# A change to a kernel

A Trainium2 kernel in raw Bass. Each change is traced through the code before it is run; then its result is given, and at the end why.

## The inputs

From the reference program:

~~~python
D_MODEL = 1024
BATCH = 1
SEQ = 512
DEPTH = 2
DEC_BATCH = 8
DEC_SEQ = 1
PAST_LEN = 2048
PAGE_SIZE = 128
N_A = DEPTH // 2
N_B = DEPTH - N_A
PLE_DIM = 256
EPS = 1e-6
GLA_HEADS = 4
GLA_DK = D_MODEL // 2
GLA_DV = D_MODEL
GLA_HK = GLA_DK // GLA_HEADS
GLA_HV = GLA_DV // GLA_HEADS
GATE_RANK = 16
GATE_NORM = 16.0
CHUNK = 64
GLA_IN = 2 * GLA_DK + 2 * GLA_DV + GATE_RANK
SB_HEADS = 16
SB_HD = D_MODEL // SB_HEADS
SB_WIDTH = SB_HEADS * SB_HD
Q_BLOCK = 128
SB_BIAS_INIT = -8.0
kernel_name = 'yoco_gla_stickbreaking_step'
_drawn_inputs = setup_inputs
def setup_inputs(seed: int = 0) -> dict:
    key = jax.random.key(seed)
    ks = jax.random.split(key, 24)
    n_pages = PAST_LEN // PAGE_SIZE
    n_pool = (DEC_BATCH * n_pages * 5) // 4
    def nrm(k, shape, scale=1.0):
        return jax.random.normal(k, shape, jnp.float32) * scale
    perm = jax.random.permutation(ks[5], n_pool)[:DEC_BATCH * n_pages]
    page_table = perm.reshape(DEC_BATCH, n_pages).astype(jnp.int32)
    return {
        'x_prompt': nrm(ks[0], (BATCH, SEQ, D_MODEL)),
        'x_sample': nrm(ks[1], (DEC_BATCH, DEC_SEQ, D_MODEL)),
        'state_gla': nrm(ks[2], (N_A, DEC_BATCH, GLA_HEADS, GLA_HK, GLA_HV), 0.3),
        'cache_k': nrm(ks[3], (n_pool, PAGE_SIZE, SB_HEADS, SB_HD)),
        'cache_v': nrm(ks[4], (n_pool, PAGE_SIZE, SB_HEADS, SB_HD)),
        'page_table': page_table,
        'p_prompt': nrm(ks[6], (DEPTH, BATCH, SEQ, PLE_DIM)),
        'p_sample': nrm(ks[7], (DEPTH, DEC_BATCH, DEC_SEQ, PLE_DIM)),
        'g_pre': 1.0 + nrm(ks[8], (DEPTH, D_MODEL), 0.05),
        'w_ple_gate': nrm(ks[9], (DEPTH, D_MODEL, D_MODEL), D_MODEL ** -0.5),
        'w_ple_up': nrm(ks[10], (DEPTH, PLE_DIM, D_MODEL), 0.5 * PLE_DIM ** -0.5),
        'g_ple': 1.0 + nrm(ks[11], (DEPTH, D_MODEL), 0.05),
        'gla_w_in': nrm(ks[12], (N_A, D_MODEL, GLA_IN), D_MODEL ** -0.5),
        'gla_w_gk2': nrm(ks[13], (N_A, GATE_RANK, GLA_DK), GATE_RANK ** -0.5),
        'gla_b_gk': nrm(ks[14], (N_A, GLA_DK), 0.1),
        'gla_g_out': 1.0 + nrm(ks[15], (N_A, GLA_HV), 0.05),
        'gla_w_out': nrm(ks[16], (N_A, GLA_DV, D_MODEL), 0.5 * GLA_DV ** -0.5),
        'g_kv': 1.0 + nrm(ks[17], (D_MODEL,), 0.05),
        'w_kv': nrm(ks[18], (D_MODEL, 2 * SB_WIDTH), D_MODEL ** -0.5),
        'sb_w_in': nrm(ks[19], (N_B, D_MODEL, 2 * SB_WIDTH), D_MODEL ** -0.5),
        'sb_bias': SB_BIAS_INIT + nrm(ks[22], (N_B, SB_HEADS), 0.3),
        'sb_w_out': nrm(ks[20], (N_B, SB_WIDTH, D_MODEL), 0.5 * SB_WIDTH ** -0.5),
        'g_final': 1.0 + nrm(ks[21], (D_MODEL,), 0.05),
    }
def setup_inputs(seed=0):
    import zlib
    import numpy as np
    out = dict(_drawn_inputs(seed))
    spreads = {}
    factors = {'cache_k': 8.0,
     'cache_v': 7.744,
     'g_ple': 8.0,
     'gla_g_out': 4.168,
     'sb_w_in': 8.0,
     'sb_bias': 8.0,
     'sb_w_out': 7.562}
    for name, (base, spread) in spreads.items():
        noise = np.random.default_rng([zlib.crc32(name.encode()), seed]).standard_normal(out[name].shape)
        drawn = base * np.exp(spread * noise) if base else spread * noise
        out[name] = __import__('jax').numpy.asarray(drawn.astype(out[name].dtype))
    for name, factor in factors.items():
        out[name] = (out[name] * factor).astype(out[name].dtype)
    return out
~~~

## The kernel

This version passes the check below. Parts that the changes do not touch are left out, as marked.

~~~python
import concourse.bass as bass
from concourse import mybir
from contextlib import ExitStack
F32 = mybir.dt.float32
F32R = mybir.dt.float32r
BF16 = mybir.dt.bfloat16
I32 = mybir.dt.int32
ALU = mybir.AluOpType
ACT = mybir.ActivationFunctionType
AX = mybir.AxisListType
P = 128
D = 1024
KT = D // P
NP_TOK = 512
NS = 8
T = NP_TOK + NS
H2 = T // 2
TB = NP_TOK // P
# ... lines 19 to 25 left out
SH, HD = 16, 64
NPG = 16
# ... lines 28 to 53 left out
NSB = len(S_BLOCKS)
# ... lines 55 to 64 left out
assert _n == NPAGES
FEW = PAGES_THROUGH[PHASES["up0"][0] - 1]
SLOT_OF = [i % 8 if i < S_WIDE else (i - S_WIDE) % 4 for i in range(NSB)]
# ... lines 68 to 73 left out
QUAD = 4
PAIR_BUF, PAIR_TURN = {}, {}
for _p in range(1, NJOBS // 2):
# ... lines 77 to 79 left out
    PAIR_TURN[_p] = sum(b == PAIR_BUF[_p] for b in PAIR_BUF.values())
ZW = NPG * P + SH
ZBANKS = ((1, 256, (1,)), (0, 512, (0, 2)), (2, 512, (3,)))
ZB = {0: (0, 0), 2: (0, P), 1: (1, 0), 3: (2, 0)}
PSEG = {0: 0, 2: 128, 1: 512, 3: 768}
SEG = {0: 0, 2: 129, 1: 514, 3: 771}
NZ = P * (1 + 2 + 3 + 4)
AB = {0: (3, 0), 1: (4, 0), 3: (4, 384), 2: (1, 256)}
AO = {0: 0, 1: 512, 3: 896, 2: 1024}
# ... lines 89 to 115 left out
QUADS = NPAGES // QUAD
PER_SAMPLE = NPG // QUAD
class Steps:
    def __init__(self, engine, sem):
        self.engine, self.sem, self.n = engine, sem, 0
# ... lines 121 to 128 left out
def build(nc, x_prompt, x_sample, state_gla, cache_k, cache_v, page_table, p_prompt, p_sample,
# ... lines 130 to 132 left out
    with ExitStack() as ctx:
        top = [(nc.sbuf_base + 63) // 64 * 64]
        def at(name, shape, dt, offset):
            return nc.alloc_sbuf_tensor_at(name, shape, dt, offset=offset)
        def size(shape, dt=F32):
            n = 2 if dt == BF16 else 4
            for s in shape[1:]:
                n *= s
            return (n + 63) // 64 * 64
        def new(name, shape, dt=F32):
            t = at(name, shape, dt, top[0])
            top[0] += size(shape, dt)
            assert top[0] <= nc.sbuf_usable_end, (name, top[0] - nc.sbuf_usable_end)
            return t
        hT = new("hT", [P, KT, T])
# ... lines 148 to 153 left out
        work = new("work", [P, 4, T])
        sqacc = new("sqacc", [P, T])
        rstd = new("rstd", [P, T])
# ... lines 157 to 171 left out
        ssq, srt, srstd = new("ssq", [P, 4]), new("srt", [P, 4]), new("srstd", [P, 4])
        off_ring = top[0]
        slot = [new(f"slot{i}", [P, D]) for i in range(4)]
        off_zq = top[0]
        zs = new("zs", [P, ZW])
        zall = at("zall", [P, NPG, P], F32, off_zq)
        qb = new("qb", [P, 2, D])
        offA = top[0]
        xa_hi, xa_lo = new("xa_hi", [P, KT, T], F32R), new("xa_lo", [P, KT, T], F32R)
        off_phase = top[0]
        top[0] = off_zq
        xs = new("xs", [P, HV])
        hsA, hsB = new("hsA", [P, SV, P]), new("hsB", [P, SV, P])
        qkS = new("qkS", [P, HV])
        vS = new("vS", [P, HV])
        qmask = new("qmask", [P, GH, NS, SW])
        gS, ogS, sgS, upS = (new(n, [P, HV]) for n in ("gS", "ogS", "sgS", "upS"))
        psS = new("psS", [SW, PLE])
        pTs = new("pTs", [P, 2, SW])
        fold = new("fold", [P, P])
        m8 = new("m8", [P, NS])
        mb = new("mb", [P, NS, SW])
        lrS = new("lrS", [SW, RANK])
        lrT = new("lrT", [RANK, SW])
        assert top[0] <= offA, top[0] - offA
        kmask = work[:, 2:4, :].rearrange("p a b -> p (a b)")[:, 0:NS * P].rearrange("p (b n) -> p b n", b=NS)
        top[0] = off_phase
        offB = off_phase
        qT = new("qT", [P, GH, NP_TOK])
        kT = new("kT", [P, GH, NP_TOK])
        gkT = new("gkT", [P, GH, NP_TOK])
        off_s0 = top[0]
        vtok = new("vtok", [P, TB, D])
        dec = new("dec", [P, GH, NCH])
        top[0] = off_s0 + size([P, TB, D]) + size([P, P])
        gT = new("gT", [P, KT, NP_TOK])
        off_small = top[0]
        chmask = new("chmask", [P, NP_TOK])
        attmask = new("attmask", [P, P])
        w2 = new("w2", [RANK, GH * HK])
        off_gla = top[0]
        kdtok = new("kdtok", [P, 2, TB, P])
        attT = new("attT", [P, 2, NP_TOK])
        off_states = top[0]
        states = new("states", [P, NCH, HV])
        gE, gD = ([at(f"{n}{i}", [P, NP_TOK], F32, off_states + (2 * i + e) * size([P, NP_TOK])) for i in range(2)]
                  for e, n in enumerate(("gE", "gD")))
        end_gla = top[0]
        xin = at("xin", [P, TB, D], F32, off_phase)
        vrows = at("vrows", [NVEC, P], F32, off_s0)
        s0 = at("s0", [P, NS * GH, HV], F32, off_s0)
        assert off_s0 + size([P, NS * GH, HV]) <= off_small
        up0T = [at(f"up0T{i}", [P, 4, NP_TOK], F32, o) for i, o in enumerate((off_phase + 2 * size([P, KT, T]), off_small))]
        oP = offA + size([P, KT, T])
        pin0 = at("pin0", [P, TB, PLE], F32, oP)
        pT_hi, pT_lo = (at(n, [P, 2, NP_TOK], F32R, oP + size([P, TB, PLE]) + i * size([P, 2, NP_TOK]))
                        for i, n in enumerate(("pT_hi", "pT_lo")))
        xn = {1: at("xn1", [P, KT, T], F32, offB), 2: at("xn2", [P, KT, T], F32, offA), 3: at("xn3", [P, KT, T], F32, oP)}
        xb_hi, xb_lo = (at(n, [P, KT, T], F32R, offB + i * size([P, KT, T])) for i, n in enumerate(("xb_hi", "xb_lo")))
        top[0] = offA
        q1T = new("q1T", [P, KT, NP_TOK])
        K1T = new("K1T", [P, KT, T])
        assert top[0] <= off_phase
        top[0] = offB + 2 * size([P, KT, T])
        g1T = new("g1T", [P, KT, T])
        off_V1 = top[0]
        V1 = new("V1", [P, TB, D])
        assert end_gla <= nc.sbuf_usable_end
        off_slots = nc.sbuf_usable_end // 64 * 64 - 4 * D * 4
        assert off_slots >= off_gla and off_slots + D * 4 >= top[0]
        slot += [at(f"slot{4 + i}", [P, D], F32, off_slots + (1 + i) % 4 * D * 4) for i in range(4)]
        up1T = at("up1T", [P, KT, T], F32, off_V1)
        pT1_hi, pT1_lo = (at(n, [P, 2, T], F32R, oP + i * size([P, 2, T])) for i, n in enumerate(("pT1_hi", "pT1_lo")))
        pin1 = at("pin1", [P, TB, PLE], F32, offA)
        ps1 = at("ps1", [NS, PLE], F32, offA + size([P, TB, PLE]))
        ystage = at("ystage", [P, TB, D], F32, offB)
        ysrow = at("ysrow", [NS, D], F32, offB + size([P, TB, D]))
        bmask, ob = qb[:, 0, :], qb[:, 1, :]
        ssig = at("ssig", [P, PAST], F32, off_zq + size([P, ZW]))
        scum = at("scum", [P, PAST + 1], F32, off_V1)
# ... lines 252 to 258 stand in the diff
        sA = {name: bank[b][:, 0:HV] for name, b in S_BANK.items()}
        sB, sC = bank[3], bank[2]
        def chunk_bank(c):
            return bank[6 + c % 2][:, (c // 2 % 2) * HV:(c // 2 % 2 + 1) * HV]
        sems = {}
        def S(name):
            if name not in sems:
                sems[name] = ctx.enter_context(nc.semaphore(name))
            return sems[name]
        block = ctx.enter_context(nc.Block())
        def weight_pair_source(p):
            name = phase_of(2 * p)
            o = (2 * p - PHASES[name][0]) * P
            w, c0 = {"q": (gla_w_in[0], 0), "k": (gla_w_in[0], 512), "v": (gla_w_in[0], 1024),
                     "g": (gla_w_in[0], 2048), "wo0": (gla_w_out[0], 0), "ple0": (w_ple_gate[0], 0),
                     "q1": (sb_w_in[0], 0), "g1": (sb_w_in[0], D), "K": (w_kv, 0), "V": (w_kv, D),
                     "wo1": (sb_w_out[0], 0), "ple1": (w_ple_gate[1], 0)}[name]
            return w.rearrange("(k p) n -> p k n", p=P)[:, :, c0 + o:c0 + o + 2 * P]
        def raw_pair(p):
            name = phase_of(2 * p)
            return w_raw[:, p % 2, :].rearrange("p (k n) -> p k n", k=2 if name[:2] == "up" else KT)
        def whole_view(j):
            return w_unsplit[PAIR_BUF[j // 2]].rearrange("p (k n) -> p k n", k=KT)[:, :, P * (j % 2):P * (j % 2 + 1)]
        def pair_buffer(p):
            return w_unsplit[PAIR_BUF[p]].rearrange("p (k n) -> p k n", k=KT)
        def split_views(j):
            k = 2 if phase_of(j)[:2] == "up" else KT
            n = 1024 // k
            return (raw_pair(j // 2)[:, :, n * (j % 2):n * (j % 2) + n],
                    w_hi[j % 2][:].rearrange("p (k n) -> p k n", k=k),
                    w_lo[j % 2][:].rearrange("p (k n) -> p k n", k=k))
        def tokens_of(x_set):
            return T if x_set >= 3 else NP_TOK
        def x_parts(n):
            hi, lo = (xa_hi, xa_lo) if X_SETS[n // KT] == "A" else (xb_hi, xb_lo)
            t = tokens_of(n // KT)
            return hi[:, n % KT, 0:t], lo[:, n % KT, 0:t]
        def x_order(n):
            return X_SPLIT.index(n // KT) * KT + n % KT
        def x_whole(n):
            return xn[n // KT][:, n % KT, 0:tokens_of(n // KT)]
        def x_gain(n):
            g0 = X_GAIN[n // KT]
            if g0 is None:
                return None
            c = g0 + (n % 2 if g0 == GOUT else n % KT)
            return gcol[:, c:c + 1]
        def last_tile(name):
            j0, n, _ = PHASES[name]
            return tiles_through(j0 + n - 1)
        def halves(ap):
            return ap.rearrange("p (t n) -> p t n", t=2)
        def by_feature(ap):
            return ap.rearrange("p (v g t) -> p v g t", v=SV, g=GH)
        assert max(map(query_job, range(NS))) < PHASES["g1"][0]
        @block.sync
        def _(sp):
            for r0, n, v in ((0, 16, g_pre), (16, 16, g_ple), (32, 8, g_kv), (GFINAL, 8, g_final),
                             (GOUT, 2, gla_g_out), (BGK, 4, gla_b_gk)):
                flat = v if len(v.shape) == 1 else v.rearrange("a b -> (a b)")
                sp.dma_start(vrows[r0:r0 + n, :], flat.rearrange("(r c) -> r c", c=P)).then_inc(S("vec_in"), 16)
            sp.dma_start(biasrow[0:1, 0:SH], sb_bias).then_inc(S("bias_in"), 16)
            sp.wait_ge(S("s_zero"), 2)
            for g in range(GH):
                sp.dma_start(xs[SW * g:SW * g + NS, :], x_sample[:, 0, g * HV:(g + 1) * HV]).then_inc(S("xs_in"), 16)
            sp.dma_start(psS[0:NS, :], p_sample[0, :, 0, :]).then_inc(S("xs_in"), 16)
            def slot_free(e):
                before = SLOT_LAST[e]
                if before is None:
                    return
                if before < NSB:
                    sp.wait_ge(S("s_used"), before + 1)
                elif before < NSB + NPAGES:
                    sp.wait_ge(S("k_used"), before - NSB + 1)
                else:
                    sp.wait_ge(S("v_used"), (before - NSB - NPAGES) // QUAD + 1)
            def load_block(i):
                name, k = S_BLOCKS[i]
                w, c0 = {"qk": (gla_w_in[0], 0), "v": (gla_w_in[0], 1024), "g": (gla_w_in[0], 2048), "wo": (gla_w_out[0], 0),
                         "up": (w_ple_up[0], 0), "ple": (w_ple_gate[0], 0), "q1": (sb_w_in[0], 0)}[name]
                slot_free(i)
                sp.dma_start(slot[SLOT_OF[i]][:], w[k * P:(k + 1) * P, c0:c0 + D]).then_inc(S(f"slot_in{SLOT_OF[i]}"), 16)
# ... lines 341 to 377 left out
        def _(pool):
# ... lines 379 to 436 left out
            part = bmask.rearrange("p (h d) -> p h d", d=HD)
            own.then(nc.gpsimd.affine_select(out=part, in_=part, compare_op=ALU.not_equal, fill=1.0, base=0,
                                             pattern=[[1, SH], [0, HD]], channel_multiplier=-1))
            own.then(nc.gpsimd.affine_select(out=part, in_=part, compare_op=ALU.not_equal, fill=1.0, base=32,
                                             pattern=[[1, SH], [0, HD]], channel_multiplier=-1))
            own.then(nc.gpsimd.affine_select(out=part, in_=part, compare_op=ALU.not_equal, fill=1.0, base=64,
                                             pattern=[[1, SH], [0, HD]], channel_multiplier=-1))
            nc.gpsimd.affine_select(out=part, in_=part, compare_op=ALU.not_equal, fill=1.0, base=96,
                                    pattern=[[1, SH], [0, HD]], channel_multiplier=-1).then_inc(S("bmask"), 1)
# ... lines 446 to 448 left out
        def _(act):
# ... lines 450 to 575 left out
            def v_rows(u):
# ... lines 577 to 579 left out
                nc.scalar.copy(vtok[:, :, u * P:(u + 1) * P], bank[4].rearrange("p (b n) -> p b n", b=TB)).then_inc(S("v_out"), 1)
# ... lines 581 to 683 left out
            def kv_tile(t):
                u = t % 8
                dst = V1[:, :, u * P:(u + 1) * P]
# ... lines 687 to 691 left out
                nc.scalar.copy(dst, bank[4].rearrange("p (b n) -> p b n", b=TB))
# ... lines 693 to 699 left out
                if t % 4 == 3:
                    out = (k_sample if t < 8 else v_sample)[:, 0].rearrange("b h d -> b (h d)")
                    c0 = (u - 3) * P
                    act.dma_start(out[:, c0:c0 + 512], sqacc[0:NS, 0:512]).then_inc(S("kv_ss"), 16)
                if t == 15:
                    act.dma_start(v_prompt[0].rearrange("(b p) h d -> p b (h d)", p=P), V1[:, :, :]).then_inc(S("v_st"), 16)
            def sample_sigmoids(g):
                act.wait_ge(S("z_t"), g + 1)
                c = slice(g * 512, (g + 1) * 512)
                nc.scalar.activation(scum[:, c], bank[6 + g % 2], ACT.Sigmoid, bias=nbiascol[:], scale=-HD ** -0.5)
                nc.scalar.activation(ssig[:, c], bank[6 + g % 2], ACT.Sigmoid, bias=biascol[:],
                                     scale=HD ** -0.5).then_inc(S("s1_sig"), 1)
# ... lines 712 to 714 left out
            def head_sigmoids(h):
                if h >= 2:
                    act.wait_ge(S("at_t"), h - 1)
                for e, (bk, cols, blocks) in enumerate(ZBANKS):
                    act.wait_ge(S("z_p"), h * len(ZBANKS) + e + 1)
                    for q in blocks:
                        c0, n = ZB[q][1], (q + 1) * P
                        nc.scalar.activation(pcum[h % 2][:, SEG[q]:SEG[q] + n], bank[bk][:, c0:c0 + n], ACT.Sigmoid,
                                             bias=nbiasbc[:, h:h + 1], scale=-HD ** -0.5)
                    p0 = PSEG[blocks[0]]
                    nc.scalar.activation(psig[h % 2][:, p0:p0 + cols], bank[bk][:, 0:cols], ACT.Sigmoid,
                                         bias=biasbc[:, h:h + 1], scale=HD ** -0.5).then_inc(S("sig_p"), 1)
# ... lines 727 to 753 left out
            for c in range(2):
                act.wait_ge(S("pt"), 3 + c)
                nc.scalar.copy(pT1_hi[:, c, 0:NP_TOK], bank[4 + c])
                nc.scalar.copy(pT1_hi[:, c, NP_TOK:T], bank[(3, 6)[c]][:, 0:NS]).then_inc(S("pt_hi"), 1)
            act.wait_ge(S("v_used"), NPAGES // QUAD)
# ... lines 759 to 780 left out
            for k in range(KT):
                act.wait_ge(S("yt_t"), k + 1)
                nc.scalar.copy(ystage[:, :, k * P:(k + 1) * P], bank[4 + k % 2].rearrange("p (b n) -> p b n", b=TB))
                nc.scalar.copy(ysrow[:, k * P:(k + 1) * P], bank[6 + k % 2][0:NS, 0:P]).then_inc(S("y_out"), 1)
        @block.vector
        def _(dve):
# ... lines 787 to 811 left out
            def recip(i):
                dve.wait_ge(S("r_sqrt"), i + 1)
                t = NP_TOK if i < 2 else T
# ... lines 815 to 915 left out
            nc.vector.tensor_copy(hT[:, :, NP_TOK:T].rearrange("p (g v) t -> p v g t", v=SV),
                                  by_feature(sB[:, 0:HV])[:, :, :, 0:NS]).then_inc(S("s_h"), 1)
            s_recip(3)
            def score_pages(job, part=0, parts=1):
                pages = pages_at(job - 1)
                for n in pages[len(pages) * part // parts:len(pages) * (part + 1) // parts]:
                    at, b = slot[SLOT_OF[NSB + n]][:], n // NPG
                    if on_pool(n):
                        dve.wait_ge(S("k_mul_pool"), pool_pages(n + 1))
                    else:
                        dve.wait_ge(S("qb_in"), b + 1)
                        dve.wait_ge(S(f"slot_in{SLOT_OF[NSB + n]}"), 16 * SLOT_TURN[NSB + n])
                        own.then(nc.vector.tensor_tensor(at, at, qb[:, b % 2, :], ALU.mult))
                    nc.vector.tensor_reduce(zall[:, n % NPG, b * SH:(b + 1) * SH], at.rearrange("p (h d) -> p h d", d=HD),
# ... lines 930 to 985 left out
            attm = attmask[:].bitcast(I32).unsqueeze(1).to_broadcast([P, TB, P])
            dve.wait_ge(S("att_zero"), 1)
            for u in range(8):
# ... lines 989 to 995 left out
                if u % 2 == 0:
                    dve.wait_ge(S("att_mm"), h + 1)
                    nc.vector.copy_predicated(attT[:, h % 2, :].rearrange("p (b n) -> p b n", b=TB), attm,
                                              bank[5].rearrange("p (b n) -> p b n", b=TB)).then_inc(S("att_out"), 1)
# ... lines 1000 to 1029 left out
            def add_gated(j, u, up, n):
                t = T if wide(j) else NP_TOK
# ... lines 1032 to 1034 left out
                    score_pages(j, 0, 2)
                dve.wait_ge(S("sigm"), n + 1)
                own.then(nc.vector.tensor_tensor(g, g, up, ALU.mult))
                nc.vector.tensor_tensor(hT[:, u, 0:t], hT[:, u, 0:t], g, ALU.add).then_inc(S("h_new"), 1)
            for u in range(8):
                j = PHASES["wo0"][0] + u
                add_residual(j, u)
                score_pages(j)
            for u in range(8):
                j = PHASES["ple0"][0] + u
                if u == 0:
                    recip(1)
                add_gated(j, u, up0T[u // 4][:, u % 4, :], 8 + u)
                score_pages(j, 1, 2)
            for u in range(8):
                j = PHASES["q1"][0] + u
                if u == 0:
                    recip(2)
                normed(j, q1T[:, u, :])
                score_pages(j)
            def sample_rows(b):
                dve.wait_ge(S("v_used"), (b + 1) * PER_SAMPLE)
                if b == 0:
                    dve.wait_ge(S("bmask"), 1)
                nc.vector.tensor_tensor(ob.rearrange("p (t n) -> p t n", t=2), pp[3][:, :, :],
                                        bmask.rearrange("p (t n) -> p t n", t=2), ALU.mult).then_inc(S("ob"), 1)
            def sample_gate(b):
                dve.wait_ge(S("sf_mm"), b + 1)
                nc.vector.tensor_tensor(g1T[:, :, NP_TOK + b], g1T[:, :, NP_TOK + b], bank[6][:, 0:KT],
                                        ALU.mult).then_inc(S("so1_used"), 1)
            score_pages(PHASES["g1"][0])
            for i in range(24):
                u = i % 8
                j = PHASES["g1"][0] + i
                if 8 <= i < 23:
                    split_lo(j + 1)
                quad = i - 8
                done = quad // PER_SAMPLE - 1 if quad > 0 and quad % PER_SAMPLE == 0 else None
                if done is not None:
                    sample_rows(done)
                if i < 8:
                    normed(j, g1T[:, u, :])
                    if i >= 4:
                        x_lo(4 * KT + 2 * i - 8, hT[:, 2 * i - 8, :])
                        x_lo(4 * KT + 2 * i - 7, hT[:, 2 * i - 7, :])
                    dve.wait_ge(S("sigm"), 16 + u + 1)
                    nc.vector.tensor_tensor(g1T[:, u, :], g1T[:, u, :], work[:, 2 + u % 2, :], ALU.mult).then_inc(S("silu"), 1)
                elif i < 16:
                    normed(j, K1T[:, u, :])
                else:
                    if u >= 2:
                        dve.wait_ge(S("kv_t"), 8 + u - 1)
                    normed(j, work[:, 2 + u % 2, :])
                if i == 7:
                    split_lo(j + 1)
                if done is not None:
                    sample_gate(done)
                if i == 3:
                    nc.vector.memset(scum[:, PAST:PAST + 1], 1.0)
                    dve.wait_ge(S("s1_sig"), 4)
                    own.then(nc.vector.tensor_tensor_scan(scum[:, PAST - 1::-1], scum[:, PAST - 1::-1],
                                                          ones[:, 0:1].to_broadcast([P, PAST]), 1.0, ALU.mult, ALU.mult))
                    nc.vector.tensor_tensor(ssig[:], ssig[:], scum[:, 1:PAST + 1], ALU.mult).then_inc(S("a_s"), 1)
            for i in range(2):
                for q in range(TB):
                    c = SEG[q] + (q + 1) * P
                    own.did(nc.vector.memset(pcum[i][:, c:c + 1], 1.0))
            def head_products(h):
                A, C = psig[h % 2], pcum[h % 2]
                for e, (_, _, blocks) in enumerate(ZBANKS):
                    dve.wait_ge(S("sig_p"), h * len(ZBANKS) + e + 1)
                    for q in blocks:
                        n, s = (q + 1) * P, SEG[q]
                        rev = C[:, s + n - 1:s - 1:-1] if s else C[:, n - 1::-1]
                        own.did(nc.vector.tensor_tensor_scan(rev, rev, ones[:, 0:1].to_broadcast([P, n]), 1.0,
                                                             ALU.mult, ALU.mult))
                own.wait()
                for q in range(TB):
                    n, s = (q + 1) * P, SEG[q]
                    a = A[:, PSEG[q]:PSEG[q] + n]
# ... lines 1115 to 1128 stand in the diff
                quad = 16 + h
                if quad % PER_SAMPLE == 0:
                    sample_rows(quad // PER_SAMPLE - 1)
                if h % 2 == 0 and h:
                    gate_pair(h // 2 - 1)
                head_weights(h)
                if quad % PER_SAMPLE == 0:
                    sample_gate(quad // PER_SAMPLE - 1)
                if h + 1 < SH:
                    head_products(h + 1)
            gate_pair(SH // 2 - 1)
            sample_rows(NS - 1)
            sample_gate(NS - 1)
            for c in range(2):
                dve.wait_ge(S("pt_hi"), 3 + c)
                embed_lo(pT1_hi[:, c, 0:NP_TOK], pT1_lo[:, c, 0:NP_TOK], bank[4 + c], False)
                embed_lo(pT1_hi[:, c, NP_TOK:T], pT1_lo[:, c, NP_TOK:T], bank[(3, 6)[c]][:, 0:NS], True)
            j = PHASES["up1"][0]
            split_lo(j)
            split_lo(j + 1)
            dve.wait_ge(S("v_st"), 16)
            up_tiles(j, [up1T[:, c, :] for c in range(4)])
            split_lo(j + 2)
            up_tiles(j + 1, [up1T[:, 4 + c, :] for c in range(4)])
            for i in range(KT):
                x_lo(5 * KT + i, g1T[:, i, :])
            for u in range(8):
                j = PHASES["wo1"][0] + u
                split_lo(j + 1)
                add_residual(j, u)
                x_lo(6 * KT + u, hT[:, u, :])
            for u in range(8):
                j = PHASES["ple1"][0] + u
                split_lo(j + 1)
                if u == 0:
                    recip(3)
                add_gated(j, u, up1T[:, u, :], 24 + u)
            recip(4)
            for k in range(KT):
                if k >= 2:
                    dve.wait_ge(S("yt_t"), k - 1)
                nc.vector.scalar_tensor_tensor(work[:, 2 + k % 2, :], hT[:, k, :], gcol[:, GFINAL + k:GFINAL + k + 1],
                                               rstd[:], ALU.mult, ALU.mult).then_inc(S("y_t"), 1)
        @block.tensor
        def _(pe):
            pe.wait_ge(S("consts"), 1)
            pe.wait_ge(S("vec_in"), 96)
            nc.tensor.transpose(bank[7][:, 0:NVEC], vrows[:, :], ident[0:NVEC, 0:NVEC]).then_inc(S("gcol_t"), 1)
            def s_transposed(src):
                for v in range(SV):
                    last = nc.tensor.transpose(sB[:, v * P:(v + 1) * P], src[:, v * P:(v + 1) * P], ident[:])
                last.then_inc(S("s_t"), 1)
            def s_sum(i):
                pe.wait_ge(S("s_sq"), i)
                c = (0, 0, 2, 3)[i]
                nc.tensor.matmul(sC[:, 320:321], fold[:], ssq[:, c:c + 1], start=True, stop=True).then_inc(S("s_fold"), 1)
            def s_rows(name, hs):
                n = dict(S_STAGES)[name]
                out = sA[name]
                for k in range(n):
                    i = S_FIRST[name] + k
                    pe.wait_ge(S(f"slot_in{SLOT_OF[i]}"), 16 * SLOT_TURN[i])
                    w = slot[SLOT_OF[i]]
                    x = pTs[:, k, :] if name == "up" else hs[:, k % SV, SW * (k // SV):SW * (k // SV + 1)]
                    for g in range(GH):
                        if name == "qk":
                            cols = w[:].rearrange("p (s h n) -> p h s n", s=2, h=GH)[:, g]
                            dst = out[SW * g:SW * (g + 1), :].rearrange("p (s n) -> p s n", s=2)
                        else:
                            cols, dst = w[:, g * HV:(g + 1) * HV], out[SW * g:SW * (g + 1), :]
                        last = nc.tensor.matmul(dst, x, cols, start=(k == 0), stop=(k == n - 1), skip_group_check=True)
                    last.then_inc(S("s_used"), 1)
            def product(j, x0, wait_x=False):
                m = tiles_through(j) - 1
                if unsplit(j):
                    pe.wait_ge(S(f"w_in{PAIR_BUF[j // 2]}"), 16 * PAIR_TURN[j // 2])
                else:
                    pe.wait_ge(S("w_split"), splits_through(j))
                if m >= 2:
                    pe.wait_ge(S("evac"), m - 1)
# ... lines 1209 to 1272 left out
            def token_major(src, done, samples=True):
                for b in range(TB):
                    last = nc.tensor.transpose(bank[4][:, b * P:(b + 1) * P], src[:, b * P:(b + 1) * P], ident[:])
                if samples:
                    last = nc.tensor.transpose(bank[5][0:NS, 0:P], src[:, NP_TOK:T], ident[:])
# ... lines 1278 to 1303 left out
            for k in range(KT):
                if k >= 3:
                    pe.wait_ge(S("x_T"), k - 2)
                for b in range(TB):
# ... lines 1308 to 1350 left out
            def s_attend(b):
# ... lines 1352 to 1354 left out
                for h in range(GH):
                    last = nc.tensor.matmul(sB[SW * h:SW * (h + 1), HV:2 * HV], qmask[:, h, b, :], s0[:, b * GH + h, :],
                                            start=(b == 0), stop=(b == NS - 1), skip_group_check=True)
# ... lines 1358 to 1400 left out
            def gla_scores(h):
# ... lines 1402 to 1406 left out
                for b in range(TB):
# ... lines 1408 to 1411 left out
                for b in range(TB):
# ... lines 1413 to 1425 left out
            def gla_output(h):
                pe.wait_ge(S("att_out"), h + 1)
                pe.wait_ge(S("st_step"), (h + 1) * NCH)
                for vt in range(2):
                    for b in range(TB):
                        nc.tensor.matmul(bank[6 + vt][:, b * P:(b + 1) * P],
                                         vtok[:, b, h * HV + vt * P:h * HV + (vt + 1) * P],
                                         attT[:, h % 2, b * P:(b + 1) * P], start=(b == 0), stop=False, skip_group_check=True)
                    for c in range(1, NCH):
                        last = nc.tensor.matmul(bank[6 + vt][:, c * CH:(c + 1) * CH],
                                                states[:, c - 1, vt * P:(vt + 1) * P],
                                                qT[:, h, c * CH:(c + 1) * CH], start=False, stop=(c == NCH - 1),
                                                skip_group_check=True)
                last.then_inc(S("o_mm"), 1)
            def gla_square_sum(h):
                pe.wait_ge(S("o_out"), h + 1)
                pe.wait_ge(S("kd_out"), min(h + 2, GH))
                for vt in range(2):
                    last = nc.tensor.matmul(bank[4], ones[:], work[:, vt, 0:NP_TOK], start=(vt == 0), stop=(vt == 1))
                last.then_inc(S("oss_mm"), 1)
            for u in range(8):
                h = u // 2
                product(PHASES["g"][0] + u, 0)
                if u == 0:
                    v_tile(7)
                if u % 2 == 0:
                    if h:
                        gla_output(h - 1)
                    gla_scores(h)
                else:
                    if h:
                        gla_square_sum(h - 1)
                    gla_states(h)
                queries_at(PHASES["g"][0] + u)
            def embedded(pin, c, bk):
                for b in range(TB):
                    last = nc.tensor.transpose(bank[bk][:, b * P:(b + 1) * P], pin[:, b, c * P:(c + 1) * P], ident[:])
                return last
            gla_output(GH - 1)
            pe.wait_ge(S("p_in"), 16)
            embedded(pin0, 0, 5).then_inc(S("pt"), 1)
            gla_square_sum(GH - 1)
            pe.wait_ge(S("p_ready"), 1)
            embedded(pin0, 1, 5).then_inc(S("pt"), 1)
            for u in range(2):
                up_product(PHASES["up0"][0] + u, pT_hi, pT_lo, 2)
                queries_at(PHASES["up0"][0] + u)
            for u in range(8):
                product(PHASES["wo0"][0] + u, KT, wait_x=(u == 0))
                if u:
                    add_squares(1, u - 1)
                queries_at(PHASES["wo0"][0] + u)
            for u in range(8):
                product(PHASES["ple0"][0] + u, 2 * KT, wait_x=(u == 0))
                if u == 0:
                    add_squares(1, KT - 1)
                else:
                    add_squares(2, u - 1)
                queries_at(PHASES["ple0"][0] + u)
            for u in range(8):
                product(PHASES["q1"][0] + u, 3 * KT, wait_x=(u == 0))
                if u == 0:
                    add_squares(2, KT - 1)
                queries_at(PHASES["q1"][0] + u)
            def kv_transposes(t):
                pe.wait_ge(S("evac"), PHASES["K"][2] + t + 1)
                if t:
                    pe.wait_ge(S("kv_out"), t)
                token_major(K1T[:, t, :] if t < 8 else work[:, 2 + t % 2, :], S("kv_t"))
            def sample_scores_back(g):
                if g == 0:
                    pe.wait_ge(S("k_used"), NPAGES)
                    pe.wait_ge(S("r_sqrt"), 3)
                if g >= 2:
                    pe.wait_ge(S("s1_sig"), g - 1)
                for c in range(4):
                    last = nc.tensor.transpose(bank[6 + g % 2][:, c * P:(c + 1) * P], zall[:, g * 4 + c, :], ident[:])
                last.then_inc(S("z_t"), 1)
            def sample_weights_back(g):
                if g == 0:
                    pe.wait_ge(S("a_s"), 1)
                if g >= 2:
                    pe.wait_ge(S("zs_out"), g - 1)
                for c in range(4):
                    j = g * 4 + c
                    last = nc.tensor.transpose(bank[6 + g % 2][:, c * P:(c + 1) * P], ssig[:, j * P:(j + 1) * P], ident[:])
# ... lines 1512 to 1517 stand in the diff
                    for q in blocks:
                        c0, n = ZB[q][1], (q + 1) * P
                        nc.tensor.matmul(bank[bk][:, c0 + n - P:c0 + n], identb[:], maskneg[:],
                                         start=(q != 2), stop=False, skip_group_check=True)
                    for q in blocks:
                        c0, n = ZB[q][1], (q + 1) * P
                        last = nc.tensor.matmul(bank[bk][:, c0:c0 + n], q1T[r:r + HD, i, q * P:(q + 1) * P],
                                                K1T[r:r + HD, i, 0:n], start=False, stop=True, skip_group_check=True)
                    last.then_inc(S("z_p"), 1)
            def weights_back(h):
                pe.wait_ge(S("a_p"), h + 1)
                if h:
                    pe.wait_ge(S("at_out"), h)
                for kb in (0, 1, 3, 2):
                    bk, c0 = AB[kb]
                    if bk == ZBANKS[0][0] and h + 1 < SH:
                        pe.wait_ge(S("sig_p"), (h + 1) * len(ZBANKS) + 1)
                    for q in range(kb, TB):
# ... lines 1536 to 1551 stand in the diff
                e0 = NSB + NPAGES + m0
                for e in range(e0, e0 + QUAD):
                    pe.wait_ge(S(f"slot_in{SLOT_OF[e]}"), 16 * SLOT_TURN[e])
                if j0 == 0 and b:
                    pe.wait_ge(S("so1_used"), b)
                for t in range(2):
                    for g in range(QUAD):
                        c = (j0 + g) * P + b * SH
                        last = nc.tensor.matmul(pp[3][32 * g:32 * g + 32, t, :], zs[:, c:c + 32],
                                                slot[SLOT_OF[e0 + g]][:, t * 512:(t + 1) * 512],
                                                start=(j0 == 0), stop=(j0 == NPG - QUAD), skip_group_check=True)
                last.then_inc(S("v_used"), 1)
            def sample_features(b):
                pe.wait_ge(S("ob"), b + 1)
                for i in range(KT):
                    last = nc.tensor.matmul(bank[6][:, i:i + 1], ob[:, i * P:(i + 1) * P], ones[:, 0:1], start=True, stop=True)
                last.then_inc(S("sf_mm"), 1)
            pe.wait_ge(S("qb_in"), NS)
            for i in range(24):
                product(PHASES["g1"][0] + i, (4 if i >= 8 else 3) * KT, wait_x=(i == 8))
                if i in (1, 2):
                    sample_scores_back(2 * i - 2)
                    sample_scores_back(2 * i - 1)
                if i in (5, 6):
                    sample_weights_back(2 * i - 10)
                    sample_weights_back(2 * i - 9)
                if i == 8:
                    pe.wait_ge(S("zs_out"), 4)
                    pe.wait_ge(S("zs_pad"), 1)
                if i >= 8:
                    if i > 8 and (i - 8) % PER_SAMPLE == 0:
                        sample_features((i - 8) // PER_SAMPLE - 1)
                    value_quad(QUAD * (i - 8))
                if i >= KV_LAG + 8:
                    kv_transposes(i - KV_LAG - 8)
            for t in range(16 - KV_LAG, 16):
                kv_transposes(t)
            scores(0)
            pe.wait_ge(S("kv_out"), 16)
# ... lines 1591 to 1604 stand in the diff
            pe.wait_ge(S("u1_out"), KT)
            for c in range(2):
                embedded(pin1, c, 4 + c)
                nc.tensor.transpose(bank[(3, 6)[c]][:, 0:NS], ps1[:, c * P:(c + 1) * P],
                                    ident[0:NS, 0:NS]).then_inc(S("pt"), 1)
            for u in range(2):
                up_product(PHASES["up1"][0] + u, pT1_hi, pT1_lo, 4)
            for u in range(8):
                product(PHASES["wo1"][0] + u, 5 * KT, wait_x=(u == 0))
            for u in range(8):
                product(PHASES["ple1"][0] + u, 6 * KT, wait_x=(u == 0))
                if u == 0:
                    square_sum(3)
            square_sum(4)
            for k in range(KT):
                pe.wait_ge(S("y_t"), k + 1)
                if k >= 2:
                    pe.wait_ge(S("y_out"), k - 1)
                src = work[:, 2 + k % 2, :]
                for b in range(TB):
                    nc.tensor.transpose(bank[4 + k % 2][:, b * P:(b + 1) * P], src[:, b * P:(b + 1) * P], ident[:])
                nc.tensor.transpose(bank[6 + k % 2][0:NS, 0:P], src[:, NP_TOK:T], ident[:]).then_inc(S("yt_t"), 1)
KV_LAG = 1
_INS = ['x_prompt', 'x_sample', 'state_gla', 'cache_k', 'cache_v', 'page_table', 'p_prompt', 'p_sample',
        'g_pre', 'w_ple_gate', 'w_ple_up', 'g_ple', 'gla_w_in', 'gla_w_gk2', 'gla_b_gk', 'gla_g_out', 'gla_w_out',
        'g_kv', 'w_kv', 'sb_w_in', 'sb_bias', 'sb_w_out', 'g_final']
_OUTS = [(1, 512, 1024), (8, 1, 1024), (1, 1, 4, 128, 256), (1, 8, 4, 128, 256),
         (1, 512, 16, 64), (1, 512, 16, 64), (8, 1, 16, 64), (8, 1, 16, 64)]
def kernel(**inputs):
    import numpy as _np
    import concourse.bacc as _bacc
    from concourse import mybir as _mybir
    from concourse.bass_utils import run_bass_kernel_spmd as _run
    nc = _bacc.Bacc("TRN2", target_bir_lowering=False, num_devices=1)
    arrays, args = {}, []
    for name in _INS:
        a = _np.ascontiguousarray(inputs[name])
        arrays[f"in_{name}_dram"] = a
        args.append(nc.dram_tensor(f"in_{name}_dram", a.shape, _mybir.dt.from_np(a.dtype), kind="ExternalInput").ap())
    for i, shape in enumerate(_OUTS):
        args.append(nc.dram_tensor(f"out_{i}_dram", shape, F32, kind="ExternalOutput").ap())
    build(nc, *args)
    r = _run(nc, [arrays], core_ids=[0])
    return tuple(r.results[0][f"out_{i}_dram"] for i in range(len(_OUTS)))
~~~

## The check

Each version is built for the chip and then run in the instruction-level simulator with its race detector on. The run must end, and the outputs must be finite and agree with the reference within bounds. A version can fail by a data race, a semaphore race, a deadlock, NaN or inf, wrong values, a read of memory that it has not written, or a refusal by the build. The simulator fills memory that was never written with NaN and refuses most reads of bytes that still belong to an earlier tile. The race detector takes semaphore waits and drains, with what follows from them, as order. Queue order serves between TensorE's matmuls and transposes, except in the row-tile case below; on another engine it does not order a compute instruction's write after an earlier compute instruction's read, whatever the distance. It also counts as data races, when nothing orders them, two engines on one PSUM bank and 32-partition quadrant, reads included; two matmuls from different row tiles of one tiling mode into one bank and quadrant; and two Pool instructions in which different Q7 cores both read or both write the same 16 partitions, the cores being counted from each operand's start partition. A wait on an engine's compute instruction covers its earlier compute instructions. Most reads of SBUF or PSUM bytes last written under another tensor's name are refused, padding included.

## Change 1, to the kernel above

~~~diff
--- before.py
+++ after.py
@@ -252,7 +252,8 @@
         pz = size([P, NZ + 4])
         psig = [at(f"psig{i}", [P, NZ], F32, offB + i * pz) for i in range(2)]
         pcum = [at(f"pcum{i}", [P, NZ + 4], F32, offB + (2 + i) * pz) for i in range(2)]
-        pat = at("pat", [P, NZ], F32, offB + 4 * pz)
+        pat = [at(f"pat{i}", [P, NZ], F32, offB + (4 + i) * pz) for i in range(2)]
+        assert 6 * pz <= 2 * size([P, KT, T])
         w_unsplit = [w_raw[:, 0, :], w_raw[:, 1, :]] + [at(f"w_unsplit{i}", [P, 2048], F32, off_split + i * 8192)[:] for i in range(2)]
         pp = [ctx.enter_context(nc.psum_tensor(f"pp{i}", [P, 2, 512], F32)) for i in range(4)]
         bank = [pp[i // 2][:, i % 2, :] for i in range(8)]
@@ -1115,14 +1116,14 @@
                     last = nc.vector.tensor_tensor(a, a, C[:, s + 1:s + n + 1], ALU.mult)
                 last.then_inc(S("a_p"), 1)
             def gate_pair(i):
-                dve.wait_ge(S("o_p"), 2 * i + 2)
+                dve.wait_ge(S("o_p"), i + 1)
                 nc.vector.tensor_tensor(g1T[:, i, 0:NP_TOK], bank[5], g1T[:, i, 0:NP_TOK], ALU.mult).then_inc(S("u1_out"), 1)
             def head_weights(h):
                 dve.wait_ge(S("at_t"), h + 1)
-                if h:
-                    dve.wait_ge(S("o_p"), h)
+                if h >= 2:
+                    dve.wait_ge(S("o_p"), h // 2)
                 for bk, b0, c0, n in ((3, 0, 0, 512), (4, 0, 512, 512), (1, 256, 1024, 256)):
-                    last = nc.vector.tensor_copy(pat[:, c0:c0 + n], bank[bk][:, b0:b0 + n])
+                    last = nc.vector.tensor_copy(pat[h % 2][:, c0:c0 + n], bank[bk][:, b0:b0 + n])
                 last.then_inc(S("at_out"), 1)
             head_products(0)
             for h in range(SH):
@@ -1512,6 +1513,8 @@
                 last.then_inc(S("a_t"), 1)
             def scores(h):
                 i, r = h // 2, (h % 2) * HD
+                if h >= 2:
+                    pe.wait_ge(S("at_out"), h - 1)
                 for e, (bk, _, blocks) in enumerate(ZBANKS):
                     if h:
                         pe.wait_ge(S("sig_p"), (h - 1) * len(ZBANKS) + e + 1)
@@ -1536,16 +1539,17 @@
                         last = nc.tensor.transpose(bank[bk][:, c0 + (q - kb) * P:c0 + (q - kb + 1) * P],
                                                    psig[h % 2][:, PSEG[q] + kb * P:PSEG[q] + (kb + 1) * P], ident[:])
                 last.then_inc(S("at_t"), 1)
-            def values(h):
-                r = (h % 2) * HD
-                pe.wait_ge(S("at_out"), h + 1)
-                if h >= 2 and h % 2 == 0:
-                    pe.wait_ge(S("u1_out"), h // 2)
+            def values(i):
+                pe.wait_ge(S("at_out"), 2 * i + 2)
+                if i:
+                    pe.wait_ge(S("u1_out"), i)
                 for kb in range(TB):
                     n = (TB - kb) * P
-                    last = nc.tensor.matmul(bank[5][r:r + HD, kb * P:NP_TOK], V1[:, kb, h * HD:(h + 1) * HD],
-                                            pat[:, AO[kb]:AO[kb] + n], start=(kb == 0), stop=(kb == TB - 1),
-                                            skip_group_check=True)
+                    for e in range(2):
+                        h, r = 2 * i + e, e * HD
+                        last = nc.tensor.matmul(bank[5][r:r + HD, kb * P:NP_TOK], V1[:, kb, h * HD:(h + 1) * HD],
+                                                pat[e][:, AO[kb]:AO[kb] + n], start=(kb == 0), stop=(kb == TB - 1),
+                                                skip_group_check=True)
                 last.then_inc(S("o_p"), 1)
             def value_quad(m0):
                 b, j0 = m0 // NPG, m0 % NPG
@@ -1591,14 +1595,15 @@
             for h in range(SH):
                 if h + 1 < SH:
                     scores(h + 1)
+                if (15 + h) % PER_SAMPLE == 0:
+                    value_quad(QUAD * (15 + h))
                 weights_back(h)
                 if (16 + h) % PER_SAMPLE == 0:
                     sample_features((16 + h) // PER_SAMPLE - 1)
-                    values(h)
-                    value_quad(QUAD * (16 + h))
                 else:
                     value_quad(QUAD * (16 + h))
-                    values(h)
+                if h % 2:
+                    values(h // 2)
             sample_features(NS - 1)
             pe.wait_ge(S("so1_used"), NS)
             pe.wait_ge(S("p1_in"), 32)
~~~

### Trace

1. The diff, in order.
- Allocation: `pat` becomes two buffers at offB + 4·pz and offB + 5·pz, with an assert.
- `gate_pair(i)`: its `o_p` wait goes from 2i+2 to i+1.
- `head_weights(h)`: waits `o_p` >= h//2 from h=2 on, and writes `pat[h % 2]`.
- `scores(h)`: a new wait `at_out` >= h-1 from h=2 on.
- `values(i)`: handles a pair of heads on bank 5, with one `o_p` increment per pair.
- PE main loop: the first quad of a sample moves to the following trip, before `weights_back`, and `values(h // 2)` runs on odd h.

2. Space and old owners. NZ = 1280, so one buffer with padding is 1284·4 = 5136 bytes, rounded to pz = 5184. Six take 31104. `size([P, KT, T])` is 8·520·4 = 16640, and twice that is 33280, so the assert holds and `g1T` at offB + 33280 is clear. `pat[1]` covers 25920 to 31040, which lies inside `xb_lo` (16640 to 33280). Could an older product still read `xb_lo` when `pat[1]` is written? The first write is in `head_weights(1)`, after `at_t` >= 2. That increment follows every product up to i=23 on PE, and a wait covers earlier TensorE instructions. The three copies write columns 0:512, 512:1024 and 1024:1280, which is all 1280, before `values(0)` reads them under the same name. Later, `x_lo` may write `xb_lo` again only after `gate_pair(7)` has waited for `o_p` >= 8. `ystage` and `ysrow` end at 20480, below the buffer.

3. Reuse of `pat`. Head 0 writes pat[0] and head 1 pat[1]. `values(0)` waits `at_out` >= 2 and reads both. Head 2 waits `o_p` >= 1 before overwriting pat[0], and head 3 waits `o_p` >= 1 for pat[1]. Heads 8 and 9 wait 4, which is `values(3)`, reader of heads 6 and 7. Heads 14 and 15 wait 7, which is `values(6)`, reader of heads 12 and 13. Each count names the last reader.

4. Bank 1. It holds scores in columns 0:256 and the block-2 transposes in 256:512. The removed per-head `values` wait `at_out` >= h+1 used to hold back the next scores. Can `scores` now write bank 1 while DVE copies from it? Trip h calls `scores(h+1)`, and the latest transposes issued are `weights_back(h-1)`, copied by `head_weights(h-1)`, which raises `at_out` to h. The added line waits for (h+1)-1 = h. At h=1, `scores(2)` waits 1; at h=14, `scores(15)` waits 14. `scores(1)` precedes all transposes. In the other direction, `weights_back(h)` waits `sig_p` for head h+1's first bank before writing bank 1, and `at_out` >= h for banks 3, 4 and 1. Both sides of this bank stay ordered.

5. Bank 5. `values(i)` issues M=64 matmuls alternating between partitions 0:64 and 64:128. Does `start=True` of one head clear the other's bits? The Trainium skill's PSUM page gives the zero region as the bank times the written quadrants. Head e=0 writes quadrants 0 and 1, e=1 quadrants 2 and 3, so the groups are independent. Both heads use K=128, so there is one row tile and only the column tiles differ. For kb=0 columns 0:512 start; kb=1, 2 and 3 add into 128:512, 256:512 and 384:512, with widths 384, 256 and 128 matching AO offsets 512, 1024 and 896. The indices 2i+e choose the right `V1` columns. The operands are fp32 SBUF tensors, as before. Before the next start, `values(i)` waits `u1_out` >= i, raised by `gate_pair(i-1)` after its bank-5 read. `gate_pair(i)` waits i+1 and the last increment is attached to the last matmul in queue order. The earlier `kv_out` reads are closed by `pe.wait_ge(S("kv_out"), 16)`.

6. Value quads. Is any quad lost or doubled?
- h=0: 16 % 4 = 0, so only `sample_features(3)` runs.
- h=1: (15+1) % 4 = 0 issues quad 16, then quad 17.
- h=2, h=3: quads 18 and 19.
- h=4: features only; h=5: quads 20 and 21.
- h=13: quads 28 and 29; h=15: quad 31.

All of 16..31 appear once, in ascending order, so `v_used` counts and slot turns keep their meaning.

7. Banks 6 and 7. Quad 16 starts sample 4 and must follow the reads of sample 3. `value_quad(64)` has b=4, j0=0 and waits `so1_used` >= 4, raised by `sample_gate(3)` after the bank-6 read; the earlier `sample_rows(3)` read of both banks lies behind `ob`, on which `sample_features(3)` waited. `sample_rows(4)` in DVE trip 4 waits `v_used` >= 20, which quads 16..19 supply by PE trip 3. `ob` is rewritten only after DVE waited `sf_mm` for its previous reader. The move does not open this pair.

8. Is there a cycle of waits? Trip 0: PE issues `scores(1)`, then `weights_back(0)` needs `sig_p` for head 1, which ACT reaches without an `at_t` wait. `sample_features(3)` needs `ob` = 4; DVE trip 0 gives it from `v_used` = 16. DVE then copies head 0 and gates sample 3. Trip 1: `scores(2)` needs `at_out` 1, present. Quad 16 needs `so1_used` 4, present. `weights_back(1)` needs `a_p` 2, given by `head_products(1)` at the end of DVE trip 0, and `sig_p` >= 7, given by head 2's first bank from `scores(2)` and `at_t` 1. `values(0)` needs `at_out` 2, which DVE trip 1 gives with no `o_p` wait.

9. A middle trip: DVE trip 4 needs `v_used` 20, then `o_p` 2 from `values(1)`. PE trip 3 issues that after quad 19, and it needs `at_out` 4 and `u1_out` 1, both from DVE trips 2 and 3. PE trip 4 then gets `ob` and `at_out` 4. Last trip: `values(7)` needs `at_out` 16 and `u1_out` 7; `gate_pair(6)` runs in DVE trip 14. After the loop `gate_pair(7)` gets `o_p` 8. With quads 16 and 17 back to back, quad 17's slots wait at most for quad 16, which PE issues before it. No printed wait closes a loop.

10. Do other readers of `o_p` keep old counts? The printed waits are in `gate_pair` and `head_weights` only, both updated. Lines around the SP and ACT loops are left out; nothing printed shows another one. `psig` and `pcum` reuse still runs through `at_t` and `a_p`, whose increments are unaltered.

11. Weighing: the riskiest new access is `scores(h+1)` writing bank 1 with `head_weights(h-1)` possibly still copying, since the old ordering wait moved away. `pe.wait_ge(S("at_out"), h - 1)` closes it exactly. The second is `pat[1]` over `xb_lo`, closed by `at_t`. No fault is found in the printed lines, so the forecast is that the run ends with matching values; the remaining doubt is an unprinted wait on `o_p`.

Verdict before the run: it passes the check (chance of passing: 88 in 100).

### Result

The version passed the check. It also gave the right result on a Trainium2 chip.

## Why change 1 passed

A near version failed with a data race:

~~~text
PsumBankConflict: PSUM bank conflict (core 0): DVE READ(pp0) and the earlier PE WRITE(pp0) both use PSUM bank 1, partitions 0-31, and nothing orders them: the earlier instruction is PE instruction #2629 and engine DVE is only synchronized with PE instructions through #2620.
Prior Instruction I-10241 :  PE Matmult wait:S[sig_p]>=4 out=[dt.float32@pp0_set+640:[[1024, 128], [1, 128]]] in=[dt.bfloat16@maskneg_61_set:[[128, 128], [1, 128]], dt.bfloat16@identb_60_set:[[128, 128], [1, 128]]] start_tensor_calc=True stop_tensor_calc=False tile_size=(128, 128) tile_position=(0, 0) 
[cut]
~~~

From that version to this one:

~~~diff
--- before.py
+++ after.py
@@ -1514,4 +1514,6 @@
             def scores(h):
                 i, r = h // 2, (h % 2) * HD
+                if h >= 2:
+                    pe.wait_ge(S("at_out"), h - 1)
                 for e, (bk, _, blocks) in enumerate(ZBANKS):
                     if h:
~~~

The riskiest place is PSUM bank 1. `scores` writes its columns 0:256, and `head_weights` copies `bank[1][:, 256:512]`. Before the change, `values(h - 1)` waited `at_out` >= h before `scores(h + 1)` was issued. With `values` called once per pair, that order is gone on even h-1, and `pe.wait_ge(S("at_out"), h - 1)` in `scores` replaces it.

The near version lacks only this wait. Its message names a PE matmul with `wait:S[sig_p]>=4`, output `pp0+640`. `(h-1)*len(ZBANKS)+e+1` = 4 gives h=2, e=0, and 640 is bank 1, column 128: the mask matmul of block 1 in `scores(2)`. The DVE reader is likely the bank-1 copy of `head_weights(0)`. The `sig_p` wait covers only ScalarE's reads of the bank. In the passing version `scores(2)` waits `at_out` >= 1, attached to that copy.

The deciding rule is that two engines on one bank and quadrant must be ordered even at disjoint columns. The message shows it, and the Trainium skill's PSUM page says such a pair raises `PSUM_COLLISION`. The near version on a chip: not run. Bank 5 holds because the two heads write different quadrants, whose bits the page treats as separate.

The trace in hindsight. The forecast was right. Step 4 decided it: it found that the old wait inside `values` had moved away, and counted the new one as h for `scores(h+1)`, with 1 at `scores(2)` and 14 at `scores(15)`. Recounted: pz 5184, six buffers 31104 against 33280, quads 16 to 31 once each, `o_p` ending at 8. Step 9's bound on the slot waits for the value quads rests on left-out slot lines, and step 10 left open an unprinted `o_p` wait. The pass settles for this input that neither hangs the run: the run ended and no count was missed.

To carry over. When a per-item consumer is merged into a per-pair one, list the waits it carried and check each later writer of the same PSUM bank and quadrant for a replacement, even where the columns are disjoint.
